# A change to a kernel

A Trainium2 kernel in raw Bass. Each change is traced through the code before it is run; then its result is given, and at the end why.

## The inputs

From the reference program:

~~~python
D_MODEL = 1024
BATCH = 1
SEQ = 256
DEPTH = 2
N_META = 16
N_EVEN = (DEPTH + 1) // 2
N_ODD = DEPTH // 2
EPS = 1e-6
CONV_CH = D_MODEL // 2
CONV_WIDTH = 31
SB_HEADS = 8
SB_HEAD_DIM = 64
SB_WIDTH = SB_HEADS * SB_HEAD_DIM
Q_BLOCK = 128
EVEN_IN = 2 * CONV_CH + 3 * SB_WIDTH
EVEN_MIX = CONV_CH + SB_WIDTH
LRU_WIDTH = 1408
LRU_BLOCKS = 16
LRU_BLOCK_DIM = LRU_WIDTH // LRU_BLOCKS
LRU_CONV_WIDTH = 4
LRU_C = 8.0
D_FF = 2688
N_EXPERTS = 8
TOP_K = 2
D_FF_EXPERT = 3584
kernel_name = 'hybrid_conv_stickbreak_rglru_moe'
_drawn_inputs = setup_inputs
def setup_inputs(seed: int = 0) -> dict:
    key = jax.random.key(seed)
    ks = list(jax.random.split(key, 40))
    D = D_MODEL
    PE, PO = N_EVEN, N_ODD
    def nrm(k, shape, scale):
        return scale * jax.random.normal(k, shape, jnp.float32)
    def gain(k, shape):
        return 1.0 + 0.05 * jax.random.normal(k, shape, jnp.float32)
    u = jax.random.uniform(ks[26], (PO, LRU_WIDTH), jnp.float32, 0.9, 0.999)
    p = u ** (1.0 / LRU_C)
    lru_lambda = jnp.log(p) - jnp.log1p(-p)
    return {
        'x': nrm(ks[0], (BATCH, SEQ, D), 1.0),
        'meta_tokens': nrm(ks[1], (N_META, D), 1.0),
        'mix_norm_even': gain(ks[2], (PE, D)),
        'w_in_even': nrm(ks[3], (PE, D, EVEN_IN), D ** -0.5),
        'conv_w': nrm(ks[4], (PE, CONV_WIDTH, CONV_CH), CONV_WIDTH ** -0.5),
        'conv_b': nrm(ks[5], (PE, CONV_CH), 0.01),
        'conv_ln_g': gain(ks[6], (PE, CONV_CH)),
        'conv_ln_b': nrm(ks[7], (PE, CONV_CH), 0.01),
        'q_norm_g': gain(ks[8], (PE, SB_HEAD_DIM)),
        'k_norm_g': gain(ks[9], (PE, SB_HEAD_DIM)),
        'w_out_even': nrm(ks[10], (PE, EVEN_MIX, D), EVEN_MIX ** -0.5),
        'ffn_norm_even': gain(ks[11], (PE, D)),
        'ffn_w_gate': nrm(ks[12], (PE, D, D_FF), D ** -0.5),
        'ffn_w_up': nrm(ks[13], (PE, D, D_FF), D ** -0.5),
        'ffn_w_down': nrm(ks[14], (PE, D_FF, D), D_FF ** -0.5),
        'mix_norm_odd': gain(ks[15], (PO, D)),
        'w_in_odd': nrm(ks[16], (PO, D, 2 * LRU_WIDTH), D ** -0.5),
        'lru_conv_w': nrm(ks[17], (PO, LRU_CONV_WIDTH, LRU_WIDTH), LRU_CONV_WIDTH ** -0.5),
        'lru_conv_b': nrm(ks[18], (PO, LRU_WIDTH), 0.01),
        'gate_r_w': nrm(ks[19], (PO, LRU_BLOCKS, LRU_BLOCK_DIM, LRU_BLOCK_DIM), LRU_BLOCK_DIM ** -0.5),
        'gate_r_b': nrm(ks[20], (PO, LRU_WIDTH), 0.01),
        'gate_i_w': nrm(ks[21], (PO, LRU_BLOCKS, LRU_BLOCK_DIM, LRU_BLOCK_DIM), LRU_BLOCK_DIM ** -0.5),
        'gate_i_b': nrm(ks[22], (PO, LRU_WIDTH), 0.01),
        'lru_lambda': lru_lambda,
        'w_out_odd': nrm(ks[23], (PO, LRU_WIDTH, D), LRU_WIDTH ** -0.5),
        'ffn_norm_odd': gain(ks[24], (PO, D)),
        'router_w': nrm(ks[25], (PO, D, N_EXPERTS), D ** -0.5),
        'moe_w_gate': nrm(ks[27], (PO, N_EXPERTS, D, D_FF_EXPERT), D ** -0.5),
        'moe_w_up': nrm(ks[28], (PO, N_EXPERTS, D, D_FF_EXPERT), D ** -0.5),
        'moe_w_down': nrm(ks[29], (PO, N_EXPERTS, D_FF_EXPERT, D), D_FF_EXPERT ** -0.5),
    }
def setup_inputs(seed=0):
    import zlib
    import numpy as np
    out = dict(_drawn_inputs(seed))
    spreads = {}
    factors = {'conv_ln_b': 3.759, 'q_norm_g': 2.806, 'gate_r_b': 31.391, 'gate_i_b': 8.0}
    for name, (base, spread) in spreads.items():
        noise = np.random.default_rng([zlib.crc32(name.encode()), seed]).standard_normal(out[name].shape)
        drawn = base * np.exp(spread * noise) if base else spread * noise
        out[name] = __import__('jax').numpy.asarray(drawn.astype(out[name].dtype))
    for name, factor in factors.items():
        out[name] = (out[name] * factor).astype(out[name].dtype)
    return out
~~~

## The kernel

This version passes the check below. Parts that the changes do not touch are left out, as marked.

~~~python
import numpy as np
import concourse.bass as bass
from concourse import mybir
from contextlib import ExitStack
F32 = mybir.dt.float32
F32R = mybir.dt.float32r
I32 = mybir.dt.int32
ALU = mybir.AluOpType
ACT = mybir.ActivationFunctionType
AX = mybir.AxisListType
D = 1024
SEQ = 256
META = 16
T = SEQ + META
KD = D // 128
# ... lines 16 to 23 left out
KF = D_FF // 128
LRU = 1408
KL = LRU // 128
LRU_BLOCK = 88
# ... lines 28 to 34 stand in the diff
SMALL = 64
VEC = {}
_at = 0
for _name, _n in (("mix_norm_even", KD), ("ffn_norm_even", KD), ("mix_norm_odd", KD), ("conv_w", CONV_W * CT),
# ... lines 39 to 51 left out
for _name, _n in (("ident", 128), ("headblk", 128), ("tri_ge", 128), ("tri_lt", 128), ("iota", 128),
                  ("hide", NS), ("tie", NE * NE), ("erow", NE), ("zero8", NE),
                  ("first", NE), ("turn_of", (NE - 1) * NE)):
# ... lines 55 to 59 left out
def shape_constants():
# ... lines 61 to 79 left out
    put("first", 1000.0 * (e[None, :] == 0))
# ... lines 81 to 86 left out
def unit_table():
# ... lines 88 to 95 left out
    for at in range(0, CONV_W, 16):
        units.append(("diag", at, min(16, CONV_W - at), 128))
# ... lines 98 to 108 left out
    at = 0
    for ms in BAND_UNITS:
        n = sum(2 * len(band_inputs(m)) for m in ms)
        units.append(("band", at, n, 128))
        at += n
    for c in range((KL + 1) // 2):
        units.append(("w_in_odd", 256 * c, KD, min(256, LRU - 256 * c)))
    for k0 in range(0, KL, 2):
        units.append(("w_out_odd", k0, min(2, KL - k0), D))
    return units
UNITS = unit_table()
U_CONV, U_Q, U_K, U_V, U_DIAG, U_OUT_E = 0, 4, 6, 8, 10, 12
# ... lines 121 to 125 left out
U_OUT_O = U_GELU + (KL + 1) // 2
U_MOE = U_OUT_O + (KL + 1) // 2
assert U_MOE == len(UNITS)
# ... lines 129 to 133 left out
assert sorted(CONV_ORDER) == [(s, c) for s in range(CONV_W) for c in range(CONV_PE)]
PAD = CONV_W - 1
RAW = 7
MOE_RAW = 14
HI = 6
WIDTH = 2048
PER_ITEM = 3 * sum(WIDTHS) * D // (128 * WIDTH)
assert PER_ITEM % MOE_RAW == 0 and PER_ITEM % HI == 0
MAX_EXTRA = 4
ITEMS = NE + MAX_EXTRA + 1
LAG = 5
# ... lines 145 to 149 left out
assert [m for ms in SCAN_AT.values() for m in ms] == list(range(KL))
AHEAD, GATES_AHEAD = 4, 3
def n_units(s):
    return WIDTHS[s] * D // (128 * WIDTH)
def g_unit(s):
    return sum(2 * n_units(x) for x in range(s)) + sum(n_units(x) for x in range(s - 1))
def u_unit(s):
# ... lines 157 to 162 stand in the diff
    return n * i + c
def of_large(b, n, c):
    return b[0] * n + (n * b[1] + c)
def after_item(i, d):
    return (i[0], i[1] + d) if isinstance(i, tuple) else i + d
def trunk_kernel(nc, a, out):
    base = [(nc.sbuf_base + 63) // 64 * 64]
    ctx = ExitStack()
    def sb(name, shape, dt=F32):
        n = 4
        for s in shape[1:]:
            n *= s
        t = nc.alloc_sbuf_tensor_at(name, shape, dt, offset=base[0])
# ... lines 176 to 181 stand in the diff
        whi = [sb(f"whi{i}", [128, WIDTH], F32R) for i in range(HI)]
        con = sb("con", [128, NCON])
        vec = sb("vec", [128, NVEC])
        ones = sb("ones", [128, 128])
        eps = sb("eps", [128, 1])
        lam_top = base[0]
# ... lines 188 to 191 left out
        lam_end = base[0]
        router_g = sb("router_g", [128, KD, NE])
        top = base[0]
        h = sb("h", [128, KD, T])
        hn_top = base[0]
# ... lines 197 to 200 left out
        phase = base[0]
# ... lines 202 to 218 left out
        e_end = base[0]
        base[0] = phase
# ... lines 221 to 226 left out
        f_end = base[0]
        base[0] = phase
        xb_hi = sb("xb_hi", [128, KL, T], F32R)
        xb_lo = sb("xb_lo", [128, KL, T], F32R)
        over_xb = base[0]
        xc = sb("xc", [128, KL, T])
        base[0] -= 4 * KL * T
        gg = sb("gg", [128, KL, SEQ])
        base[0] += 4 * KL * (T - SEQ)
# ... lines 236 to 239 left out
        o_end = base[0]
        tt_end = hn_top + 4 * KL * T
        base[0] = hn_top + 2 * 4 * KD * T
        h_tok = sb("h_tok", [128, 2, D])
        base[0] = top + 4 * KD * T
        acc = sb("acc", [128, 2, D])
        sel_m = sb("sel_m", [128, 2, CHUNK])
        sel_t = sb("sel_t", [128, 2 * CHUNK])
        cmpa = sb("cmpa", [128, 2 * NE, NE])
        cmpb = sb("cmpb", [128, 2 * NE, NE])
# ... lines 250 to 255 stand in the diff
        xe_lo = sb("xe_lo", [128, KD, CHUNK], F32R)
        base[0] -= 2 * 4 * KD * CHUNK
# ... lines 258 to 270 stand in the diff
        chosen = sb("chosen", [128, 2, NE])
        ex = sb("ex", [128, 2, NE])
        gates = sb("gates", [128, 2, NE])
        pos = sb("pos", [128, 2, NE])
# ... lines 275 to 279 left out
        m_end = base[0]
        base[0] = lam_top
        count = sb("count", [128, NE])
        over = sb("over", [128, NE])
        cum = sb("cum", [128, NE])
        cap = sb("cap", [128, NE])
        pick = sb("pick", [128, MAX_EXTRA + 1, NE])
# ... lines 287 to 298 stand in the diff
        over_xb_raw = sb("over_xb_raw", [128, WIDTH])
        over_gates_raw = [sb(f"over_gates_raw{i}", [128, WIDTH]) for i in range(6)]
# ... lines 301 to 308 stand in the diff
            o, n = CON[name]
            return con[:, o:o + n]
        def v(name, i=0, n=1):
            o = VEC[name][0] + i
# ... lines 313 to 320 left out
        raw_full = [sem(f"raw_full{i}") for i in range(RAW)]
        moe_full = [sem(f"moe_full{i}") for i in range(MOE_RAW)]
# ... lines 323 to 325 left out
        unit_used = sem("unit_used")
# ... lines 327 to 367 left out
        silu_ready, h_ready, turned, ht_hi_ready, ht_ready = (
            sem(n) for n in ("silu_ready", "h_ready", "turned", "ht_hi_ready", "ht_ready"))
# ... lines 370 to 377 left out
        def unit_source(u):
            name, at, k, w = UNITS[u]
            if name == "band":
                return a["band"][:, at * 128:(at + k) * 128].rearrange("p (k m) -> p k m", m=128)
            if name in ("w_v", "w_out_odd"):
                return view[name][:, at:at + k, :]
            if name == "ffn_w_down":
                return view[name][:, at[1]:at[1] + k, at[0]:at[0] + w]
            return view[name][:, 0:k, at:at + w]
# ... lines 387 to 390 left out
        def loads(u):
            return sum(UNITS[x][0] != "diag" for x in range(u % RAW, u + 1, RAW))
# ... lines 393 to 404 left out
        def by_token(n, cols=slice(0, T)):
# ... lines 406 to 411 left out
            return [d for d in range(u - AHEAD, u - 1) if d >= 0 and u == d + (2 if d < U_BAND else AHEAD)]
        def lo(u):
            return raw_lo[u % RAW][:, :]
        def moe_lo(k):
# ... lines 416 to 434 stand in the diff
            h_t = a["h_t"].rearrange("p (k t) -> p k t", k=KD)
            w0 = raw[0][:, :].rearrange("p (k m) -> p k m", k=KD)
            sp.dma_start(h[:, 0:4], h_t[:, 0:4]).then_inc(h_in[0], 16)
            sp.dma_start(vec[:, :], a["vec"]).then_inc(params_in, 16)
            sp.dma_start(w0[:, 0:4], unit_source(0)[:, 0:4]).then_inc(first_in, 16)
            sp.dma_start(h[:, 4:8], h_t[:, 4:8]).then_inc(h_in[1], 16)
            sp.dma_start(w0[:, 4:8], unit_source(0)[:, 4:8]).then_inc(raw_full[0], 16)
            for u in range(1, U_MOE):
                if u == 2:
                    sp.dma_start(con[:, :], a["con"]).then_inc(con_in, 16)
                if u >= RAW:
                    sp.wait_ge(unit_used, u - RAW + 1)
                if u == U_FFN1 + 12:
                    sp.dma_start(gain_k[:, :], a["gain"].rearrange("o (k p) -> p (o k)", p=128), allow_slow_non_contiguous=True)                        .then_inc(gain_k_in, 16)
# ... lines 449 to 451 left out
                sp.dma_start(raw[u % RAW][:, 0:k * w].rearrange("p (k m) -> p k m", k=k), unit_source(u))\
                    .then_inc(raw_full[u % RAW], 16)
            sp.wait_ge(unit_used, U_OUT_O)
            sp.dma_start(gain[:, :], a["gain"].to_broadcast([128, D])).then_inc(gain_in, 16)
            w_gate = a["moe_w_gate"][0].rearrange("e (k p) f -> e p k f", p=128)
            w_up = a["moe_w_up"][0].rearrange("e (k p) f -> e p k f", p=128)
# ... lines 458 to 482 stand in the diff
            def expert_of(n):
                return sp.value_load(head_i[0:1, bass.ds(n, 1)], min_val=0, max_val=NE - 1)
            load_expert(0, 0, first=True)
            sp.wait_ge(head_ready, 1)
            with sp.Fori(0, (NE - 2) // 2) as p:
# ... lines 488 to 490 left out
            sp.wait_ge(head_ready, 2)
            extra = sp.value_load(head_i[0:1, 0:1], min_val=0, max_val=MAX_EXTRA)
            with sp.If(extra > 0):
                with sp.Fori(0, extra) as j:
                    load_expert(j + NE, expert_of(j + NE))
            for n in range(4):
                c, part = n // 2, slice(512 * (n % 2), 512 * (n % 2) + 512)
                sp.wait_ge(acc_added, 4 * extra + (4 * NE - 3 + n))
                sp.dma_start(out[0, 128 * c:128 * c + 128, part], acc[:, c, part]).then_inc(stored, 16)
            sp.wait_ge(stored, 64)
# ... lines 501 to 505 left out
        def _(act):
# ... lines 507 to 511 left out
            def split_hi(u):
                if u >= HI:
                    act.wait_ge(unit_used, u - HI + 1)
# ... lines 515 to 517 left out
                act.wait_ge(raw_full[u % RAW], 16 * loads(u))
                w = unit_width(u)
                act.activation(whi[u % HI][:, 0:w], raw[u % RAW][:, 0:w], ACT.Copy).then_inc(hi_ready, 1)
            def diagonals(u):
                act.wait_ge(con_in, 16)
                act.wait_ge(tap_lo_ready, 1)
                at, n, w = UNITS[u][1:]
                for j in range(n):
                    last = act.activation(whi[u % HI][:, w * j:w * j + w], cst("ident"), ACT.Copy,
                                          scale=tap_hi[:, at + j:at + j + 1].bitcast(F32))
                last.then_inc(hi_ready, 1)
            def inverse_root(dst, total, n, ready):
                step(act.activation(dst, total, ACT.Ln, scale=1.0 / n, bias=eps[:, 0:1]))
                act.activation(dst, dst, ACT.Exp, scale=-0.5).then_inc(ready, 1)
# ... lines 532 to 539 left out
            def late_root(n):
                act.wait_ge(ss_ready, n + 1)
                inverse_root(rs[:, 0] if n > 0 else rs0[:, :], P[:, 7, 0:T], D, root_ready)
            def first_high(half):
                act.wait_ge(raw_full[0] if half else first_in, 16)
                w = slice(unit_width(0) // 2 * half, unit_width(0) // 2 * (half + 1))
                act.activation(whi[0][:, w], raw[0][:, w], ACT.Copy).then_inc(hi_ready if half else first_hi, 1)
            def after(u):
# ... lines 548 to 556 left out
                elif U_Q <= u < U_DIAG:
                    if u == U_V + 1:
                        act.wait_ge(unit_used, u + 1)
# ... lines 560 to 567 left out
                    if u < U_V:
                        dst, c = (qf if u < U_K else kf), 2 * ((u - U_Q) % 2)
# ... lines 570 to 586 left out
                elif U_FFN1 <= u < U_FFN2 and (u - U_FFN1) % 2 == 1:
# ... lines 588 to 592 left out
                    act.activation(fsg[:, 0:n], fgs[:, 0:n], ACT.Silu).then_inc(ffn_silu, 1)
# ... lines 594 to 628 left out
                elif U_GELU <= u <= U_OUT_O:
# ... lines 630 to 632 left out
                    if u < U_OUT_O:
                        n = min(2, KL - 2 * g)
                        act.wait_ge(unit_used, u + 1)
# ... lines 636 to 642 left out
            def attention():
# ... lines 644 to 667 left out
                act.wait_ge(unit_used, U_OUT_E)
# ... lines 669 to 694 left out
            def gates(j):
                act.wait_ge(unit_used, U_BAND + j + 1)
# ... lines 697 to 719 left out
            for half in range(2):
                act.wait_ge(h_in[half], 16)
                for c in (2 * half, 2 * half + 1):
                    high_pair(0, c)
                first_high(half)
            for u in range(U_MOE):
# ... lines 726 to 736 left out
                    split_hi(u + 1)
                if u == U_BAND + 1:
                    gates(0)
                if U_GELU <= u < U_GELU + GATES_AHEAD:
# ... lines 741 to 751 stand in the diff
                    act.wait_ge(unit_used, nth(i, PER_ITEM, u - HI + 1))
                act.activation(whi[u % HI][:, :], moe_raw[k % MOE_RAW][:, :], ACT.Copy).then_inc(hi_ready, 1)
            for k in range(3):
                if k == 2:
                    act.preload_act_table_set("sqrt_and_others")
                split_item_hi(0, k)
            def turned_copy(c, half):
                k = slice(4 * half, 4 * half + 4) if half is not None else slice(0, KD)
# ... lines 760 to 780 left out
            def xe_high(i):
                act.wait_ge(gathered, nth(i, 1, 1))
                act.activation(xe_hi[:, :, :], gathered_rows(CHUNK), ACT.Copy).then_inc(xe_hi_ready, 1)
            def xe_small(i):
                act.wait_ge(gathered, nth(i, 1, 1))
                act.activation(xe_f[:, :, :], gathered_rows(SMALL), ACT.Copy).then_inc(xe_ready, 1)
            for half in range(2):
                k = slice(4 * half, 4 * half + 4)
                act.wait_ge(gathered if half else gathered_half, 1)
                act.activation(xe_hi[:, k], gathered_rows(CHUNK)[:, k], ACT.Copy)\
                    .then_inc(xe_hi_ready if half else xe_hi_half, 1)
            def finish(i, was_small):
                act.wait_ge(unit_used, nth(i, PER_ITEM, U_MOE + PER_ITEM))
                if was_small:
                    act.activation(ys[:, 0:512], P[:, 4, :], ACT.Copy).then_inc(ys_ready, 1)
                else:
                    act.activation(ys[:, :].rearrange("p (b n) -> p b n", b=2), P[:, 4:6, :], ACT.Copy).then_inc(ys_ready, 1)
            def used(i, k):
                act.wait_ge(unit_used, nth(i, PER_ITEM, U_MOE + k + 1))
            def turn_high(i, s):
                act.wait_ge(turned, nth(i, STEPS, s + 1))
                act.activation(ht_hi[:, 0:WIDTHS[s]], turn_banks(s), ACT.Copy).then_inc(ht_hi_ready, 1)
# ... lines 803 to 805 left out
            def small_turn_copy(i, s):
                act.wait_ge(turned, nth(i, STEPS, s + 1))
                act.activation(ht_f[:, 0:WIDTHS[s] // 2], small_turned(s), ACT.Copy).then_inc(ht_ready, 1)
            def large(i, first, after_small, whole=False):
# ... lines 810 to 812 left out
                for k in range(PER_ITEM):
                    if not (first and k < READY):
                        split_item_hi(i, k, after_small)
                    if after_small and k == FINISH_AT:
                        finish(after_item(i, -1), True)
                    done = k - LAG
                    for s in range(STEPS):
# ... lines 820 to 829 stand in the diff
                    turn_high(i, STEPS - 1)
                    xe_high(after_item(i, 1))
                    finish(i, False)
            def small(i, whole):
                turn_high(after_item(i, -1), STEPS - 1)
                xe_small(i)
# ... lines 836 to 842 stand in the diff
                    else:
                        small_turn_copy(i, s - 1)
                if whole:
                    small_turn_copy(i, STEPS - 1)
# ... lines 847 to 859 left out
        def _(dve):
# ... lines 861 to 865 left out
            def split_lo(u):
                dve.wait_ge(hi_ready, u + 1)
                w = unit_width(u)
                if UNITS[u][0] == "diag":
                    at, n, w = UNITS[u][1:]
                    dve.tensor_tensor(lo(u)[:, 0:n * w].rearrange("p (n w) -> p n w", n=n),
                                      cst("ident").unsqueeze(1).to_broadcast([128, n, w]),
                                      tap_lo[:, at:at + n].unsqueeze(2).to_broadcast([128, n, w]), ALU.mult)\
                        .then_inc(lo_ready, 1)
                    return
                dve.tensor_tensor(lo(u)[:, 0:w], raw[u % RAW][:, 0:w], whi[u % HI][:, 0:w].bitcast(F32),
                                  ALU.subtract).then_inc(lo_ready, 1)
            def inverse(dst, src, n, ready, at):
                dve.tensor_scalar(dst, src, 1.0 / n, EPS, ALU.mult, ALU.add).then_inc(ready, 1)
                dve.wait_ge(ready, at + 1)
                dve.reciprocal(dst, dst).then_inc(ready, 1)
# ... lines 882 to 885 left out
            def first_low(half):
                dve.wait_ge(hi_ready if half else first_hi, 1)
                w = slice(unit_width(0) // 2 * half, unit_width(0) // 2 * (half + 1))
                dve.tensor_tensor(lo(0)[:, w], raw[0][:, w], whi[0][:, w].bitcast(F32), ALU.subtract)\
                    .then_inc(lo_ready if half else first_lo, 1)
# ... lines 891 to 897 left out
            def conv(n):
                for x in range(conv_at[0], min(conv_at[0] + n, CONV_PE * CONV_W)):
# ... lines 900 to 904 left out
                    else:
                        dve.wait_ge(conv_step, CONV_ORDER.index((s - 1, c)) + 1)
# ... lines 907 to 909 left out
            def after(u):
                if u in (1, 3):
                    c = u // 2
                    x = uin[:, 2 * c:2 * c + 2]
                    dve.wait_ge(unit_used, u + 1)
# ... lines 915 to 928 left out
                elif U_Q <= u < U_DIAG:
                    if u < U_V:
                        x, c = (qf if u < U_K else kf), 2 * ((u - U_Q) % 2)
                        dve.wait_ge(unit_used, u + 1)
# ... lines 933 to 949 left out
                elif U_OUT_E <= u < U_FFN1:
                    m = 2 * (u - U_OUT_E)
                    dve.wait_ge(unit_used, u + 1)
# ... lines 953 to 958 left out
                elif U_FFN1 <= u < U_FFN2 and (u - U_FFN1) % 2 == 1:
                    j = (u - U_FFN1) // 2
                    n = min(2, KF - 2 * j)
                    dve.wait_ge(unit_used, u + 1)
# ... lines 963 to 977 left out
                elif U_FFN2 <= u < U_IN_O and (u - U_FFN2) % 3 == 2:
# ... lines 979 to 982 left out
                    dve.wait_ge(unit_used, u + 1)
# ... lines 984 to 1099 left out
            def lru_conv(u):
                j = u - U_IN_O
                n = min(2, KL - 2 * j)
                dve.wait_ge(unit_used, u + 1)
# ... lines 1104 to 1179 left out
            for u in range(U_MOE):
                if U_BAND + 4 <= u < U_GELU + 4:
                    gated_input(u - U_BAND - 4)
                if u == U_BAND + 4:
                    dve.wait_ge(unit_used, U_BAND)
# ... lines 1185 to 1199 left out
            def split_item_lo(b, k):
                u = U_MOE + k
                dve.wait_ge(hi_ready, of_large(b, PER_ITEM, u + 1))
# ... lines 1203 to 1207 left out
            for c in range(2):
                if c == 0:
                    dve.wait_ge(out_half, 1)
                else:
                    dve.wait_ge(unit_used, U_MOE)
# ... lines 1213 to 1267 left out
                step(dve.tensor_tensor(n, count[:, :], cst("first"), ALU.add))
# ... lines 1269 to 1312 left out
            def make_sel(i, small):
                for c in range(2):
                    where = item_pos[:, c, bass.ds(nth(i, 1, 0), 1)]
                    if small:
                        last = dve.tensor_scalar(sel_m[:, c].rearrange("p (r m) -> p r m", m=SMALL),
                                                 cst("iota")[:, 0:SMALL].unsqueeze(1).to_broadcast([128, 2, SMALL]),
# ... lines 1319 to 1322 left out
            def xe_low(b):
                dve.wait_ge(xe_hi_ready, of_large(b, 1, 1))
                x = P[:, 6:8, :].rearrange("p b (k t) -> p (b k) t", t=CHUNK)
                dve.tensor_tensor(xe_lo[:, :, :], x, xe_hi[:, :, :].bitcast(F32), ALU.subtract).then_inc(xe_ready, 1)
            split_item_lo((0, 0), READY_LO - 2)
            for half in range(2):
                k = slice(4 * half, 4 * half + 4)
                dve.wait_ge(xe_hi_ready if half else xe_hi_half, 1)
                dve.tensor_tensor(xe_lo[:, k], P[:, 6 + half, :].rearrange("p (k t) -> p k t", t=CHUNK),
                                  xe_hi[:, k].bitcast(F32), ALU.subtract).then_inc(xe_ready if half else xe_half, 1)
            first_places()
            split_item_lo((0, 0), READY_LO - 1)
            def finish_add(i):
                for n in range(4):
                    c, half = n // 2, n % 2
                    part = acc[:, c, 512 * half:512 * half + 512]
# ... lines 1339 to 1342 left out
            def turn_low(b, s):
                dve.wait_ge(ht_hi_ready, of_large(b, STEPS, s + 1))
                dve.tensor_tensor(ht_lo[:, 0:WIDTHS[s]], turn_banks(s), ht_hi[:, 0:WIDTHS[s]].bitcast(F32), ALU.subtract)\
                    .then_inc(ht_ready, 1)
# ... lines 1347 to 1349 left out
            def large(i, b, first, next_small, after_small, whole=False):
                if after_small:
                    xe_low(b)
                for k in range(PER_ITEM):
                    if not (first and k < READY_LO):
                        split_item_lo(b, k)
                    if first and k == 8:
                        gate_table()
                    if first and k == 10:
                        order_experts()
                    if first and k == 12:
                        order_items()
                    if first and k == 14:
                        further_chunks()
                    if first and k in range(16, 16 + 2 * (MAX_EXTRA + 1), 2):
                        further_chunk((k - 16) // 2)
                    done = k - LAG
# ... lines 1367 to 1381 stand in the diff
                    turn_low(b, STEPS - 1)
                    xe_low((b[0], b[1] + 1))
                    finish_add(i)
            def small(i, before, whole):
                turn_low(before, STEPS - 1)
                finish_add(after_item(i, -1))
                for s in range(STEPS):
                    n = WIDTHS[s] // 2
                    dve.wait_ge(unit_used, nth(i, PER_ITEM, U_MOE + u_unit(s) + n_units(s)))
                    dve.wait_ge(silu_ready, nth(i, STEPS, s + 1))
                    dve.wait_ge(turned, nth(i, STEPS, s))
                    dve.tensor_tensor(hb[:, 0:n], silu[:, 0:n], small_up(s), ALU.mult).then_inc(h_ready, 1)
# ... lines 1394 to 1409 left out
        def _(pe):
            def three(dst, w_hi, w_lo, x_hi, x_lo, start, stop, weights_move=False):
                for n, (w, x) in enumerate(((w_hi, x_hi), (w_hi, x_lo), (w_lo, x_hi))):
                    lhs, rhs = (x, w) if weights_move else (w, x)
                    last = pe.matmul(dst, lhs, rhs, start=start and n == 0, stop=stop and n == 2)
                return last
            def features(u, x_hi, x_lo, bank, k0=0, start=True, stop=True, cols=slice(0, T), norm=None, sums=None,
# ... lines 1417 to 1420 left out
                for m in range(w // 128):
                    for kk in range(k):
                        at = kk * w + m * 128
# ... lines 1424 to 1432 left out
                        last = three(P[:, bank + m, 0:n], whi[u % HI][:, at:at + 128], lo(u)[:, at:at + 128],
# ... lines 1434 to 1437 left out
                last.then_inc(unit_used, 1)
# ... lines 1439 to 1453 left out
            def first_unit():
                w = UNITS[0][3]
                for kk in range(KD):
# ... lines 1457 to 1460 left out
                    for m in range(w // 128):
                        at = kk * w + m * 128
                        last = three(P[:, pair(0) + m, 0:T], whi[0][:, at:at + 128], lo(0)[:, at:at + 128], hn_hi[:, kk],
                                     hn_lo[:, kk], kk == 0, kk == KD - 1)
                last.then_inc(unit_used, 1)
# ... lines 1466 to 1491 left out
            for u in (U_V, U_V + 1):
# ... lines 1493 to 1500 left out
                last.then_inc(unit_used, 1)
# ... lines 1502 to 1515 left out
            def taps(u):
# ... lines 1517 to 1521 left out
                at, n, w = UNITS[u][1:]
# ... lines 1523 to 1526 left out
                last.then_inc(unit_used, 1)
# ... lines 1528 to 1587 left out
            for u in range(U_FFN1, U_FFN2):
# ... lines 1589 to 1593 left out
                first = 1 if u == U_FFN1 else None
# ... lines 1595 to 1617 left out
            for u in range(U_IN_O, U_BAND):
# ... lines 1619 to 1627 left out
                first = 2 if n == 0 else None
                features(u, hn_hi, hn_lo, xb_bank(n), norm=first, sums=first)
            for u in range(U_BAND, U_GELU):
# ... lines 1631 to 1639 left out
                at = 0
# ... lines 1641 to 1650 left out
                last.then_inc(unit_used, 1)
# ... lines 1652 to 1658 left out
            for u in range(U_OUT_O, U_MOE):
                pe.wait_ge(lo_ready, u + 1)
                for kk in range(UNITS[u][2]):
                    m = 2 * (u - U_OUT_O) + kk
                    pe.wait_ge(y_lo_ready, m + 1)
                    for c in range(2):
                        if m == 0:
                            pe.wait_ge(gelu_ready, 3 + c)
                        for half in range(2):
                            at = D * kk + 512 * half
                            last = three(P[:, 4 + 2 * c + half, :], whi[u % HI][:, at:at + 512],
                                         lo(u)[:, at:at + 512], xb_hi[:, m, 128 * c:128 * c + 128],
                                         xb_lo[:, m, 128 * c:128 * c + 128], m == 0, m == KL - 1, weights_move=True)
                        if m == KL - 1 and c == 0:
                            last.then_inc(out_half, 1)
                last.then_inc(unit_used, 1)
# ... lines 1675 to 1698 left out
            def gather(i, n, first=False):
                pe.wait_ge(sel_ready, nth(i, 1, 1))
                for k in range(KD):
# ... lines 1702 to 1704 left out
                    if first and k == KD // 2 - 1:
                        last.then_inc(gathered_half, 1)
                last.then_inc(gathered, 1)
            def taken(b, k):
                pe.wait_ge(lo_ready, of_large(b, PER_ITEM, U_MOE + k + 1))
                return whi[(U_MOE + k) % HI], moe_lo(k)
            def scatter(i, was_small):
                pe.wait_ge(ys_ready, nth(i, 1, 1))
                for n in range(4):
                    c, half = n // 2, n % 2
                    tokens = slice(128 * c, 128 * c + 128)
                    if was_small:
                        last = pe.matmul(P[:, scatter_bank(n), :], sel_t[HALVES[half], tokens], ys[HALVES[half], 0:512],
                                         start=True, stop=True)
                    else:
                        last = pe.matmul(P[:, scatter_bank(n), :], sel_t[:, tokens], ys[:, 512 * half:512 * half + 512],
                                         start=True, stop=True)
                    last.then_inc(scattered, 1)
            def turn_sel(i, first):
                if not first:
                    pe.wait_ge(acc_added, nth(i, 4, 0))
                for c in range(2):
# ... lines 1727 to 1744 stand in the diff
                if s == 0:
                    pe.wait_ge(selt_ready, nth(i, 1, 1))
                elif s < STEPS - 1:
                    pe.wait_ge(ht_ready, nth(i, STEPS, s))
                for n in range(WIDTHS[s] // 128):
                    last = pe.matmul(turn_banks(s)[:, 128 * n:128 * n + 128], tile_of(hb, n),
                                     cst("ident"), is_transpose=True, start=True, stop=True)
                last.then_inc(turned, 1)
            def large_down(i, b, s):
                pe.wait_ge(ht_ready, nth(i, STEPS, s + 1))
                for q in range(n_units(s)):
                    w_hi, w_lo = taken(b, d_unit(s) + q)
                    for kk in range(2):
                        n = 2 * q + kk
                        for o in range(2):
                            w = slice(D * kk + 512 * o, D * kk + 512 * o + 512)
                            last = three(P[:, 4 + o, :], w_hi[:, w], w_lo[:, w],
                                         ht_hi[:, 128 * n:128 * n + 128], ht_lo[:, 128 * n:128 * n + 128],
                                         s == 0 and n == 0, s == STEPS - 1 and n == WIDTHS[s] // 128 - 1,
                                         weights_move=True)
                    last.then_inc(unit_used, 1)
            def large(i, b, first, next_small, after_small, whole=False):
                if first:
                    pe.wait_ge(xe_half, 1)
                else:
                    pe.wait_ge(xe_ready, nth(i, 1, 1))
# ... lines 1771 to 1783 stand in the diff
                        large_down(i, b, s - 1)
                turn(i, STEPS - 1)
                gather(after_item(i, 1), SMALL if next_small else CHUNK)
                large_down(i, b, STEPS - 1)
                if whole:
# ... lines 1789 to 1806 stand in the diff
                if s == 0:
                    pe.wait_ge(selt_ready, nth(i, 1, 1))
                else:
                    pe.wait_ge(ht_ready, nth(i, STEPS, s))
                for n in range(WIDTHS[s] // 256):
                    last = pe.matmul(small_turned(s)[:, 128 * n:128 * n + 128], tile_of(hb, n),
                                     cst("ident"), is_transpose=True, start=True, stop=True)
                last.then_inc(turned, 1)
            def small_down(i, s):
                pe.wait_ge(ht_ready, nth(i, STEPS, s + 1))
                tiles = WIDTHS[s] // 128
                for q in range(n_units(s)):
# ... lines 1819 to 1825 stand in the diff
                                             start=s == 0 and n == 0, stop=s == STEPS - 1 and n == tiles - 1)
                    last.then_inc(unit_used, 1)
# ... lines 1828 to 1835 stand in the diff
                    else:
                        small_turn(i, s - 1)
                    small_in(i, u_unit(s), s, small_up(s))
                    if s == 0:
# ... lines 1840 to 1849 left out
            gather(0, CHUNK, first=True)
# ... lines 1851 to 1864 left out
def kernel(**inputs):
# ... lines 1866 to 1870 left out
    def put(name, value):
        at, n = VEC[name]
        vecs[:, at:at + n] = value
# ... lines 1874 to 1890 left out
    for name in ("gate_r_w", "gate_i_w"):
        w = np.zeros((LRU, LRU), np.float32)
        for b in range(LRU // LRU_BLOCK):
            s = slice(LRU_BLOCK * b, LRU_BLOCK * (b + 1))
# ... lines 1895 to 1910 left out
~~~

## The check

Each version is built for the chip and then run in the instruction-level simulator with its race detector on. The run must end, and the outputs must be finite and agree with the reference within bounds. A version can fail by a data race, a semaphore race, a deadlock, NaN or inf, wrong values, a read of memory that it has not written, or a refusal by the build. The simulator fills memory that was never written with NaN and refuses most reads of bytes that still belong to an earlier tile.

## Change 1, to the kernel above

~~~diff
--- before.py
+++ after.py
@@ -28,7 +28,7 @@
 LRU_CONV = 4
 NE = 8
 FE = 3584
-WIDTHS = (1024, 1024, 1024, 512)
+WIDTHS = (1024, 1024, 1536)
 STEPS = len(WIDTHS)
 assert sum(WIDTHS) == FE
 CHUNK = 128
@@ -157,6 +157,14 @@
     return g_unit(s) + n_units(s)
 def d_unit(s):
     return g_unit(s + 1) + 2 * n_units(s + 1) if s < STEPS - 1 else PER_ITEM - n_units(s)
+GROUP = 3
+assert n_units(STEPS - 1) == 2 * GROUP and GROUP * WIDTH == 4 * WIDTHS[-1]
+FIRSTS = [k for k in range(PER_ITEM) if not (g_unit(STEPS - 1) <= k < u_unit(STEPS - 1) + n_units(STEPS - 1)
+                                             and (k - g_unit(STEPS - 1)) % GROUP)]
+def transfer_of(k):
+    first = max(x for x in FIRSTS if x <= k)
+    same = [x for x in FIRSTS if (x - first) % MOE_RAW == 0]
+    return first % MOE_RAW, len(same), same.index(first) + 1
 def nth(i, n, c):
     if isinstance(i, tuple):
         return i[0] * (2 * n) + (n * i[1] + c)
@@ -176,6 +184,7 @@
         base[0] += (n + 31) // 32 * 32
         return t
     with ctx:
+        raw_top = base[0]
         raw = [sb(f"raw{i}", [128, WIDTH]) for i in range(RAW)]
         base[0] -= RAW * 4 * WIDTH
         raw_lo = [sb(f"raw_lo{i}", [128, WIDTH], F32R) for i in range(RAW)]
@@ -250,6 +259,8 @@
         assert base[0] <= tt_end
         base[0] = tt_end
         gain = sb("gain", [128, D])
+        base[0] = tt_end
+        ys = sb("ys", [128, D])
         assert base[0] <= hn_top + 2 * 4 * KD * T
         xs = sb("xs", [128, 2, D])
         xe_hi = sb("xe_hi", [128, KD, CHUNK], F32R)
@@ -258,13 +269,12 @@
         xe_f = sb("xe_f", [128, KD, SMALL])
         base[0] += 2 * 4 * KD * CHUNK - 4 * KD * SMALL
         turn_top = base[0]
-        ht_hi = sb("ht_hi", [128, 1024], F32R)
-        ht_lo = sb("ht_lo", [128, 1024], F32R)
-        base[0] -= 2 * 4 * 1024
-        ht_f = sb("ht_f", [128, 512])
-        base[0] += 2 * 4 * 1024 - 4 * 512
+        ht_hi = sb("ht_hi", [128, WIDTHS[-1]], F32R)
+        ht_lo = sb("ht_lo", [128, WIDTHS[-1]], F32R)
         row_top = base[0]
-        ys = sb("ys", [128, D])
+        base[0] = turn_top
+        ht_f = sb("ht_f", [128, WIDTHS[-1] // 2])
+        base[0] = row_top
         st = sb("st", [128, 16])
         lg = sb("lg", [128, 2, NE])
         rank = sb("rank", [128, 2, NE])
@@ -287,12 +297,12 @@
         assert base[0] <= lam_end
         base[0] = turn_top
         xnt = sb("xnt", [128, KD, SEQ])
-        assert base[0] <= row_top
-        base[0] = row_top
+        assert base[0] <= row_top - 4 * D
+        base[0] = row_top - 4 * D
         sq = sb("sq", [128, D])
         base[0] = top
-        silu = sb("silu", [128, 1024])
-        hb = sb("hb", [128, 1024])
+        silu = sb("silu", [128, WIDTHS[-1]])
+        hb = silu
         assert base[0] <= hn_top
         base[0] = nc.sbuf_usable_end // 32 * 32 - 7 * 4 * WIDTH
         assert m_end <= base[0] and over_xb <= base[0] + 4 * WIDTH, (m_end, over_xb, base[0])
@@ -301,8 +311,19 @@
         base[0] -= 7 * 4 * WIDTH
         over_xb_lo = sb("over_xb_lo", [128, WIDTH], F32R)
         over_gates_lo = [sb(f"over_gates_lo{i}", [128, WIDTH], F32R) for i in range(6)]
-        moe_raw = over_gates_raw + [raw[(U_MOE + j) % RAW] for j in range(RAW)] + [over_xb_raw]
-        moe_raw_lo = over_gates_lo + [raw_lo[(U_MOE + j) % RAW] for j in range(RAW)] + [over_xb_lo]
+        order = [(U_MOE + j) % RAW for j in range(RAW)]
+        assert order == [4, 5, 6, 0, 1, 2, 3]
+        moe_raw = over_gates_raw[1:] + [raw[order[-1]]] + [raw[j] for j in order[:-1]] + [over_xb_raw, over_gates_raw[0]]
+        moe_raw_lo = (over_gates_lo[1:] + [raw_lo[order[-1]]] + [raw_lo[j] for j in order[:-1]]
+                      + [over_xb_lo, over_gates_lo[0]])
+        base[0] = raw_top
+        raw_0to2 = sb("raw_0to2", [128, GROUP * WIDTH])
+        base[0] = raw_top + 4 * 4 * WIDTH
+        raw_4to6 = sb("raw_4to6", [128, GROUP * WIDTH])
+        base[0] = nc.sbuf_usable_end // 32 * 32 - 7 * 4 * WIDTH
+        over_0to2 = sb("over_0to2", [128, GROUP * WIDTH])
+        over_3to5 = sb("over_3to5", [128, GROUP * WIDTH])
+        group_at = {6: raw_4to6, 9: raw_0to2, 12: over_0to2, 1: over_3to5}
         assert max(e_end, f_end, o_end) <= nc.sbuf_usable_end, (top, e_end, f_end, o_end, m_end)
         P = ctx.enter_context(nc.psum_tensor("P", [128, 8, 512], F32))
         def cst(name):
@@ -416,19 +437,26 @@
             return moe_raw_lo[k % MOE_RAW][:, :]
         def tile_of(rows, n):
             return rows[:, 256 * (n // 2):256 * (n // 2) + 256].rearrange("t (p j) -> t p j", j=2)[:, :, n % 2]
+        def flat(bank, n):
+            return P[:, bank:bank + (n + 511) // 512, :].rearrange("p b n -> p (b n)")[:, 0:n]
+        def gate_banks(s):
+            return (0, 1, 2)[0:WIDTHS[s] // 512]
+        def up_banks(s):
+            return (2, 3) if s < STEPS - 1 else (3, 6, 7)
         def turn_banks(s):
-            return P[:, 6:8, :].rearrange("p b n -> p (b n)") if s < STEPS - 1 else P[:, 1, :]
-        def wide(bank, s):
-            return P[:, bank:bank + 2, :].rearrange("p b n -> p (b n)")[:, 0:WIDTHS[s]]
+            return flat(6 if s < STEPS - 1 else 0, WIDTHS[s])
         def scatter_bank(n):
             return (6, 7, 4, 5)[n]
         HALVES = (slice(0, SMALL), slice(SMALL, 2 * SMALL))
         def small_gate(s):
-            return P[:, s % 2, 0:WIDTHS[s] // 2]
+            return flat((0, 1, 0)[s], WIDTHS[s] // 2)
         def small_up(s):
-            return P[:, 2 + s % 2, 0:WIDTHS[s] // 2]
+            return flat((2, 3, 2)[s], WIDTHS[s] // 2)
         def small_turned(s):
-            return P[:, (6, 7, 6, 5)[s], 0:WIDTHS[s] // 2]
+            return flat((6, 7, 0)[s], WIDTHS[s] // 2)
+        def small_tile(n):
+            half, at = ((0, 0), (0, 1), (1, 0), (1, 1), (0, 2), (1, 2))[n // 2]
+            return 128 * (2 * at + n % 2) + SMALL * half
         block = ctx.enter_context(nc.Block())
         @block.sync
         def _(sp):
@@ -458,25 +486,28 @@
             w_down = [a["moe_w_down"][0][:, sum(WIDTHS[0:s]):sum(WIDTHS[0:s + 1]), :]
                       .rearrange("e (q p j) m -> e q p j m", p=128, j=2) for s in range(STEPS)]
             def load_expert(i, e, first=False):
-                def load(k, src, kk):
-                    if first and k < 6:
+                def load(k, src, kk, n=1):
+                    if first and (k < 5 or k == MOE_RAW - 1):
                         sp.wait_ge(y_lo_ready, KL)
-                    elif first and k < MOE_RAW - 1:
+                    elif first and 6 <= k < 12:
                         sp.wait_ge(unit_used, U_MOE + (k - 6) - RAW + 1)
-                    elif first and k == MOE_RAW - 1:
+                    elif first and k < MOE_RAW:
                         sp.wait_ge(unit_used, U_MOE)
                     else:
-                        sp.wait_ge(unit_used, nth(i, PER_ITEM, U_MOE + k - MOE_RAW + 1))
-                    sp.dma_start(moe_raw[k % MOE_RAW][:, :].rearrange("p (k m) -> p k m", k=kk), src)\
+                        sp.wait_ge(unit_used, nth(i, PER_ITEM, U_MOE + k + n - 1 - MOE_RAW + 1))
+                    dst = moe_raw[k % MOE_RAW] if n == 1 else group_at[k % MOE_RAW]
+                    sp.dma_start(dst[:, :].rearrange("p (k m) -> p k m", k=kk), src)\
                         .then_inc(moe_full[k % MOE_RAW], 16)
                 for s in range(STEPS + 1):
                     if s < STEPS:
                         f = slice(sum(WIDTHS[0:s]), sum(WIDTHS[0:s + 1]))
-                        kk = D // 128 // n_units(s)
-                        for q in range(n_units(s)):
-                            load(g_unit(s) + q, w_gate[e, :, kk * q:kk * q + kk, f], kk)
-                        for q in range(n_units(s)):
-                            load(u_unit(s) + q, w_up[e, :, kk * q:kk * q + kk, f], kk)
+                        for at, w in ((g_unit(s), w_gate), (u_unit(s), w_up)):
+                            if s < STEPS - 1:
+                                for q in range(n_units(s)):
+                                    load(at + q, w[e, :, 2 * q:2 * q + 2, f], 2)
+                            else:
+                                for q in range(2):
+                                    load(at + GROUP * q, w[e, :, 4 * q:4 * q + 4, f], 4, GROUP)
                     if s >= 1:
                         for q in range(n_units(s - 1)):
                             load(d_unit(s - 1) + q, w_down[s - 1][e, q], 2)
@@ -741,11 +772,10 @@
                     gates(u - GATES_AHEAD - U_BAND)
                 for d in afters(u):
                     after(d)
-            def landed(i, k):
-                return nth(i, 16 * (PER_ITEM // MOE_RAW), 16 * (k // MOE_RAW + 1))
             def split_item_hi(i, k, after_small=False):
                 u = U_MOE + k
-                act.wait_ge(moe_full[k % MOE_RAW], landed(i, k))
+                slot, n, at = transfer_of(k)
+                act.wait_ge(moe_full[slot], nth(i, 16 * n, 16 * at))
                 if k < HI and after_small:
                     act.wait_ge(unit_used, nth(i, PER_ITEM, u - HI + 1 - PER_ITEM))
                 else:
@@ -820,10 +850,12 @@
                         if done == u_unit(s) - 1:
                             used(i, done)
                             if not (first and s == 0):
-                                act.wait_ge(h_ready, nth(i, STEPS, s))
-                            act.activation(silu[:, 0:WIDTHS[s]], wide(0, s), ACT.Silu).then_inc(silu_ready, 1)
-                            if s >= 1:
+                                act.wait_ge(turned, nth(i, STEPS, s))
+                            act.activation(silu[:, 0:WIDTHS[s]], flat(0, WIDTHS[s]), ACT.Silu).then_inc(silu_ready, 1)
+                            if 1 <= s < STEPS - 1:
                                 turn_high(i, s - 1)
+                    if done == g_unit(STEPS - 1):
+                        turn_high(i, STEPS - 2)
                     if done == u_unit(0) + n_units(0) - 1:
                         sel_turned(i)
                 if whole:
@@ -836,7 +868,7 @@
                 finish(after_item(i, -1), False)
                 for s in range(STEPS):
                     used(i, u_unit(s) - 1)
-                    act.wait_ge(h_ready, nth(i, STEPS, s))
+                    act.wait_ge(turned, nth(i, STEPS, s))
                     act.activation(silu[:, 0:WIDTHS[s] // 2], small_gate(s), ACT.Silu).then_inc(silu_ready, 1)
                     if s == 0:
                         sel_turned(i)
@@ -1367,15 +1399,20 @@
                     if done == u_unit(0) - 1 and after_small:
                         finish_add(after_item(i, -1))
                     for s in range(STEPS):
-                        if s >= 1 and done == u_unit(s) - 1:
+                        if s >= 1 and done == (u_unit(s) - 1 if s < STEPS - 1 else g_unit(s)):
                             turn_low(b, s - 1)
                         if done == u_unit(s) + n_units(s) - 1:
                             dve.wait_ge(unit_used, nth(i, PER_ITEM, U_MOE + done + 1))
                             dve.wait_ge(silu_ready, nth(i, STEPS, s + 1))
                             if not (first and s == 0):
                                 dve.wait_ge(turned, nth(i, STEPS, s))
-                            dve.tensor_tensor(hb[:, 0:WIDTHS[s]], silu[:, 0:WIDTHS[s]], wide(2, s), ALU.mult)\
-                                .then_inc(h_ready, 1)
+                            if s == STEPS - 1:
+                                dve.tensor_tensor(hb[:, 0:512], silu[:, 0:512], P[:, 3, :], ALU.mult)
+                                dve.tensor_tensor(hb[:, 512:WIDTHS[s]], silu[:, 512:WIDTHS[s]], flat(6, 1024), ALU.mult)\
+                                    .then_inc(h_ready, 1)
+                            else:
+                                dve.tensor_tensor(hb[:, 0:WIDTHS[s]], silu[:, 0:WIDTHS[s]], flat(2, WIDTHS[s]), ALU.mult)\
+                                    .then_inc(h_ready, 1)
                     if done == d_unit(1):
                         next_sel(i, next_small)
                 if whole:
@@ -1727,18 +1764,17 @@
                     last = pe.matmul(P[:, 7, 128 * c:128 * c + 128], sel_m[:, c], cst("ident"),
                                      is_transpose=True, start=True, stop=True)
                 last.then_inc(selt_done, 1)
-            def large_in(b, unit, s, bank, first=False):
-                kk_n = KD // n_units(s)
+            def large_in(b, unit, s, banks, first=False):
+                chunks = len(banks)
                 for q in range(n_units(s)):
-                    if first and kk_n * q == KD // 2:
+                    if first and q == n_units(s) // 2:
                         pe.wait_ge(xe_ready, 1)
                     w_hi, w_lo = taken(b, unit + q)
-                    for kk in range(kk_n):
-                        k = kk_n * q + kk
-                        for o in range(WIDTHS[s] // 512):
-                            w = slice(WIDTHS[s] * kk + 512 * o, WIDTHS[s] * kk + 512 * o + 512)
-                            last = three(P[:, bank + o, :], w_hi[:, w], w_lo[:, w], xe_hi[:, k], xe_lo[:, k],
-                                         k == 0, k == KD - 1, weights_move=True)
+                    for c in range(4):
+                        k, o = (4 * q + c) // chunks, (4 * q + c) % chunks
+                        w = slice(512 * c, 512 * c + 512)
+                        last = three(P[:, banks[o], :], w_hi[:, w], w_lo[:, w], xe_hi[:, k], xe_lo[:, k],
+                                     k == 0, k == KD - 1, weights_move=True)
                     last.then_inc(unit_used, 1)
             def turn(i, s):
                 pe.wait_ge(h_ready, nth(i, STEPS, s + 1))
@@ -1771,13 +1807,17 @@
                 for s in range(STEPS):
                     if s >= 1:
                         pe.wait_ge(silu_ready, nth(i, STEPS, s))
-                    large_in(b, g_unit(s), s, 0, first and s == 0)
+                    if s == STEPS - 1:
+                        turn(i, s - 1)
+                    large_in(b, g_unit(s), s, gate_banks(s), first and s == 0)
                     if s == 0 and after_small:
                         scatter(after_item(i, -1), True)
-                    if s >= 1:
+                    if s == STEPS - 1:
+                        pe.wait_ge(ht_ready, nth(i, STEPS, s))
+                    elif s >= 1:
                         turn(i, s - 1)
                         pe.wait_ge(h_ready, nth(i, STEPS, s))
-                    large_in(b, u_unit(s), s, 2)
+                    large_in(b, u_unit(s), s, up_banks(s))
                     if s == 0:
                         turn_sel(i, first)
                     else:
@@ -1789,18 +1829,23 @@
                     pe.wait_ge(xe_ready, nth(after_item(i, 1), 1, 1))
                     scatter(i, False)
             def arrived(i, k):
-                pe.wait_ge(moe_full[k % MOE_RAW], nth(i, 16 * (PER_ITEM // MOE_RAW), 16 * (k // MOE_RAW + 1)))
+                slot, n, at = transfer_of(k)
+                pe.wait_ge(moe_full[slot], nth(i, 16 * n, 16 * at))
                 return moe_raw[k % MOE_RAW]
             def small_in(i, unit, s, dst):
-                kk_n = KD // n_units(s)
-                half = WIDTHS[s] // 2
+                chunks = WIDTHS[s] // 512
                 for q in range(n_units(s)):
                     w = arrived(i, unit + q)
-                    for kk in range(kk_n):
-                        k = kk_n * q + kk
-                        for b in range(2):
-                            at = WIDTHS[s] * kk + half * b
-                            last = pe.matmul(dst[HALVES[b]], xe_f[:, k], w[:, at:at + half], start=k == 0, stop=k == KD - 1)
+                    for c in range(4):
+                        k, o = (4 * q + c) // chunks, (4 * q + c) % chunks
+                        if o < 2:
+                            last = pe.matmul(dst[HALVES[o], 0:512], xe_f[:, k], w[:, 512 * c:512 * c + 512],
+                                             start=k == 0, stop=k == KD - 1)
+                        else:
+                            for b in range(2):
+                                at = 512 * c + 256 * b
+                                last = pe.matmul(dst[HALVES[b], 512:768], xe_f[:, k], w[:, at:at + 256],
+                                                 start=k == 0, stop=k == KD - 1)
                     last.then_inc(unit_used, 1)
             def small_turn(i, s):
                 pe.wait_ge(h_ready, nth(i, STEPS, s + 1))
@@ -1819,7 +1864,7 @@
                     w = arrived(i, d_unit(s) + q)
                     for kk in range(2):
                         n = 2 * q + kk
-                        x = 128 * (n % (tiles // 2)) + SMALL * (n // (tiles // 2))
+                        x = small_tile(n)
                         for b in range(2):
                             at = D * kk + 512 * b
                             last = pe.matmul(P[HALVES[b], 4, :], ht_f[:, x:x + SMALL], w[:, at:at + 512],
@@ -1828,8 +1873,8 @@
             def small(i, whole):
                 pe.wait_ge(xe_ready, nth(i, 1, 1))
                 for s in range(STEPS):
-                    if s >= 2:
-                        pe.wait_ge(silu_ready, nth(i, STEPS, s - 1))
+                    if s == STEPS - 1:
+                        pe.wait_ge(silu_ready, nth(i, STEPS, s))
                     small_in(i, g_unit(s), s, small_gate(s))
                     if s == 0:
                         scatter(after_item(i, -1), False)
~~~

### Trace

1. The diff, hunk by hunk.
   - `WIDTHS` becomes (1024, 1024, 1536), so `STEPS` is 3.
   - `GROUP`, `FIRSTS` and `transfer_of` describe three-unit transfers and the `moe_full` counts.
   - `raw_top` is recorded. `ys` moves to `tt_end`, over `gain`. `ht_hi`/`ht_lo` grow to 1536 and `ht_f` to 768.
   - `sq` sits at `row_top - 4 * D`. `silu` grows to 1536 and `hb = silu`.
   - `moe_raw` is reordered, with four group tensors added.
   - PSUM maps change: gate (0,1,2), up (3,6,7) and turned 0..2 at the last large step, with new small maps and `small_tile`.
   - SP: slot waits and group loads.
   - ACT: `turned` replaces `h_ready` before silu, and `turn_high` moves.
   - DVE: `turn_low` moves and the last product is split in two.
   - PE: `large_in`, `small_in`, the position of `turn`, and the waits.

2. Unit table. `n_units` = 4, 4, 6 and `PER_ITEM` = 42. Gates start at 0, 8, 20; ups at 4, 12, 26; downs at 16, 32, 36. Every k in 0..41 is covered once, and SP's order 0-7, 8-15, 16-19, 20-31, 32-35, 36-41 is increasing. The assertion holds: 6 = 2·3 and 3·2048 = 4·1536.

3. Are the group tensors the bytes of the slots? Groups start at 20, 23, 26, 29, in slots 6, 9, 12, 1. The new list gives slots 0-4 = over_gates 1-5, 5 = raw3, 6-8 = raw4-6, 9-11 = raw0-2, 12 = over_xb, 13 = over_gates0. Group 26 covers slots 12, 13, 0, which are consecutive from the `over` base. Group 29 covers slots 1, 2, 3 = over_gates 2-4, which is `over_3to5`. Each buffer is 8192 bytes, so there is no padding. Closed by `group_at`.

4. Can a load land on live bytes?
   - First item: slots 0-4 and 13 are over_gates buffers and wait on `y_lo_ready`. Slot 5 is raw3, last used by unit U_MOE-1, and falls to `unit_used, U_MOE`; slot 12 does too. Slot 6 waits for U_MOE-6, which frees raw4.
   - Group 20 waits for count 20+2-14+1 = 9, so units 0..8 are used, slots 6-8 included. Group 26 waits for 15 (units 12-14), group 29 for 18 (units 15-17).
   - k=34 waits for 21, after unit 20. The next item's k=0 waits for 29, after unit 28, the last in slot 0.

5. Semaphore counts. Slot 1 has transfers 1, 15, 29 (n=3). Slot 0 has 0 and 14 (n=2), since unit 28 reports on slot 12. Slot 7 has 7 and 35. Units 21 and 22 map to first=20, slot 6, value 32 of 48. Could two increments to one slot be in flight together? Load 29 needs unit 17 used, hence 15 landed, and 35 needs unit 21. The full 16 is awaited each time, as the Trainium skill's DMA page requires.

6. Data layout. A group holds 4×1536 columns, with chunk 3k+o at 512·(3k+o). In `large_in`, q=3, c=0 gives 12, so k=4, o=0, the start of the second group. The last, q=5, c=3, gives 23: k=7, o=2. At width 1024, q=1, c=0 gives k=2, o=0. Each bank starts once at k=0 and stops at k=7.

7. SBUF. `ht_hi` and `ht_lo` take 12288 bytes, exactly the old 8192 plus `ys`, so `st` stays put. `xnt` ends at turn_top+8192 = row_top-4096, and the assertion holds with equality. `ys` spans hn_top+11968..16064, below 17408. `silu` takes 6144 of 8704. `gain` is a norm operand, and `ys` is first written after unit 41 of item 0, behind the PE's wait on `xe_ready`. The exact reads of `gain` and writes of `sq` are left out. `ht_lo` is written only after a `turned` of the experts.

8. Does `hb = silu` race? The product writes the bytes that it reads at the same index. The next silu must follow the transposes, and ACT now waits `turned, nth(i, STEPS, s)`. At s=1 that is turn 0, which PE issues after unit 11. It needs `selt_ready` and `h_ready` 1, both produced at done=7, so ACT at k=16 is not stuck. The unincremented first product at s=2 precedes the second on VectorE's strict FIFO queue.

9. Large PSUM, last step. PE waits for silu 2, then `turn(i, 1)` waits for `h_ready` 2, freeing banks 2 and 3, and writes 6, 7. Gate units write 0, 1, 2. Up into 6, 7 follows `ht_ready` 2, which `turn_low` raises after `ht_hi_ready`, so both readers are finished. The last turn writes 0..2 after `h_ready` 3, which follows silu 3. The gather into 6, 7 comes after it. `large_down` waits for `ht_ready` 3 before the next item can write bank 0. No bank collision results.

10. Is there a cycle? ACT takes `turn_high(i, 1)` at done=20 (k=25), when split 25 needs only units 0..19. DVE takes `turn_low` at its k=25. PE needs that before unit 26, while ACT split 26 needs only unit 20. At k=30 ACT needs unit 25 and `turned` 2. DVE's product is at k=36; ACT split 36 needs unit 30. Split 41 needs unit 35, a step-1 down unit that does not need the last turn. `down` 2 has exactly `HI` = 6 units, so all are split before `turn_high(i, 2)`. `next_sel` at done=32 is k=37, inside the loop.

11. Does `turn_high` overwrite `ht_hi` in use? Turn 1 is issued after `large_down` 0 and turn 2 after `large_down` 1. The Trainium skill's TensorE page says matmuls complete in program order, so `turned` covers those reads.

12. Small items. At s=2, o=0 and o=1 fill columns 0:512 of the two halves; o=2 splits 1024:1280 and 1280:1536 over columns 512:768. Each output stays in one bank, and the halves are separate quadrants, so the starts do not clear each other. `small_tile`: n=8 gives (0,2), x=512, features 1024..; n=10 gives (1,2), x=576, features 1280..; n=4 gives (1,0), x=64, features 512... All match. At width 1024, n=0..7 reproduces the old formula.

13. Small order. Gate 2 into banks 0, 1 follows silu 2. Up 2 into 2, 3 follows `small_turn(i, 1)`, which waits for `h_ready` 2. ACT's wait on `turned` 2 is met after gate 2, with no wait back on silu 3. The last turn writes 0, 1 after `h_ready` 3, and waits for `ht_ready` 2, which frees bank 7. The tail of `small` is left out. Its `small_down` waits for `ht_ready` 3 before the next item.

14. Weighing. No fault was found. The riskiest new access is the up product into banks 6 and 7, where turned data has just stood; `pe.wait_ge(ht_ready, nth(i, STEPS, s))` closes it. Next is `hb = silu`, closed by the `turned` waits. What remains open is the left-out readers of `gain` and writers of `sq`. The forecast is a pass.

Verdict before the run: it passes the check (chance of passing: 88 in 100).

### Result

The version read memory that it had not written, or went out of bounds.

~~~text
RuntimeError: Attempt to read data for sbuf tensor raw4_53 (id: 10) accessed memory that's potentially conflicting with
  - raw_4to6_164 (line 183, 
~~~

## Trying a fix

The message says that a read through `raw4` (id 10) meets bytes owned by `raw_4to6`; line 183 belongs to the second name, and the text is cut there. The change loads units 20 to 22 in one transfer into `raw_4to6`, slots 6 to 8. `split_item_hi` then reads unit 20 through `moe_raw[6]`, still `raw[4]`. The addresses match, the owner does not. The same slip stands for `raw_0to2`, `over_0to2` and `over_3to5`, and in `arrived`. Slot 6 also takes single units 6 and 34, and each transfer and its reads need one tensor. Making `moe_raw` hold slices of the group tensors supplies that for all twelve slots; patching readers would miss the left-out part of `split_item_lo`, which likely reads `moe_raw`. Slots 4 and 5 take no group.

~~~diff
--- before.py
+++ after.py
@@ -325,4 +325,7 @@
         over_3to5 = sb("over_3to5", [128, GROUP * WIDTH])
         group_at = {6: raw_4to6, 9: raw_0to2, 12: over_0to2, 1: over_3to5}
+        for g, group in group_at.items():
+            for j in range(GROUP):
+                moe_raw[(g + j) % MOE_RAW] = group[:, WIDTH * j:WIDTH * j + WIDTH]
         assert max(e_end, f_end, o_end) <= nc.sbuf_usable_end, (top, e_end, f_end, o_end, m_end)
         P = ctx.enter_context(nc.psum_tensor("P", [128, 8, 512], F32))
~~~

Single and grouped loads now write the tensor through which both `split_item_hi` and `arrived` read; no address, count or wait moves. The low halves keep their own tensors and are written before they are read. The risk is a left-out reader that names `raw` directly or needs a whole tensor where it now gets a slice, or a later fault at `ys`, `sq` or the three-bank steps that this early stop hid. The pass is the likelier outcome. Chance of passing: 84 in 100.

The patched version passed the check.

The run bears out that ownership was what the check refused, and no second fault showed. The message names no instruction; `split_item_hi` as the reader comes from the code. That `split_item_lo` reads `moe_raw` is a guess at left-out lines. By the code, addresses, transfers, counts and waits stay as they were, so the patch only quiets the check. The change stays whole. By the same rule, reading only the grouped units through `group_at`, and the single units of those slots through `moe_raw` as before, should also mend it; that was not run. The patched version was not run on a chip.

## Why change 1 failed

The rule that decides the case comes from the message and the check's text: the simulator refuses most reads through one tensor of bytes last written through another. Before the change, each expert transfer wrote `moe_raw[k % MOE_RAW]` and the printed readers took the same entry, so writer and reader always agreed. By the code, the `moe_full` wait stands before the read, so a chip would read the intended bytes; not run.

The trace in hindsight. Step 3 went wrong. It asked "Are the group tensors the bytes of the slots?" and closed on equal addresses, "Closed by `group_at`", assuming that equal bytes suffice. The stated check "refuses most reads of bytes that still belong to an earlier tile", and the group tensors come from `sb` calls of their own. Who wrote the bytes, and under which name, was never asked. The trace's closing list of open risks omits this aliasing.

Step 4 holds: k=12 fails `6 <= k < 12` and reaches the `unit_used, U_MOE` branch, as the trace says of slot 12.

To carry over. When a change adds a second tensor over the bytes of existing buffers, check for each transfer that its readers use the tensor it wrote through; equal addresses and correct semaphores do not satisfy this simulator.
